# A change to a kernel

A Trainium2 kernel in raw Bass. Each change is traced through the code before it is run; then its result is given, and at the end why.

## The inputs

From the reference program:

~~~python
D_MODEL = 1024
BATCH = 1
SEQ = 256
DEPTH = 1
D_MIX = D_MODEL
D_A = D_MIX // 2
D_B = D_MIX - D_A
HEAD_CH = 64
N_HEADS_A = D_A // HEAD_CH
N_HEADS_B = D_B // HEAD_CH
CONV_A_WIDTH = 3
CONV_B_WIDTH = 31
D_IN = 3 * D_A + 2 * D_B
N_GROUPS = 4
EXPERTS_PER_GROUP = 8
N_EXPERTS = N_GROUPS * EXPERTS_PER_GROUP
TOP_K_IN_GROUP = 2
D_EXPERT = D_MODEL // 2
EPS = 1e-6
DEPTH_2 = 2
CHUNK = 64
HEAD_DIM = 64
H_A = 8
LEFT_CHUNKS = 8
REL_MAX = 256
H_B = 4
H_C = 8
H_IDX = 4
D_IDX = 64
TOPK_MAX = 256
H_X = 4
MEM_LEN = 256
D_FF = -(-8 * D_MODEL // (3 * 256)) * 256
QB = 128
ROPE_THETA = 10000.0
W_A = H_A * HEAD_DIM
W_B = H_B * 2 * HEAD_DIM
W_C = H_C * HEAD_DIM
IN_SPLITS = (W_A, W_A, W_A, W_B, W_B, W_B, W_C, W_C, W_C, H_IDX * D_IDX, D_IDX, H_IDX, 3 * D_MODEL)
N_IN = 3 * W_A + 3 * W_B + 3 * W_C + H_IDX * D_IDX + D_IDX + H_IDX + 3 * D_MODEL
REL_TABLE = CHUNK + REL_MAX
_drawn_inputs = setup_inputs
def setup_inputs(seed=0):
    out = dict(first_inputs(seed))
    for name, value in second_inputs(seed + 1).items():
        if name != "x":
            out[name + "_2"] = value
    return out
def setup_inputs(seed=0):
    import zlib
    import numpy as np
    out = dict(_drawn_inputs(seed))
    spreads = {}
    factors = {'b_route_group': 8.0, 'b_route_expert': 3.048, 'norm_cross_2': 6.014, 'mem_norm_2': 4.153}
    for name, (base, spread) in spreads.items():
        noise = np.random.default_rng([zlib.crc32(name.encode()), seed]).standard_normal(out[name].shape)
        drawn = base * np.exp(spread * noise) if base else spread * noise
        out[name] = __import__('jax').numpy.asarray(drawn.astype(out[name].dtype))
    for name, factor in factors.items():
        out[name] = (out[name] * factor).astype(out[name].dtype)
    return out
~~~

## The kernel

This version passes the check below. Parts that the changes do not touch are left out, as marked.

~~~python
from contextlib import ExitStack
import numpy as np
import concourse.bass as bass
from concourse import mybir
F32 = mybir.dt.float32
F32R = mybir.dt.float32r
I32 = mybir.dt.int32
ALU = mybir.AluOpType
ACT = mybir.ActivationFunctionType
AX = mybir.AxisListType
P = 128
SEQ = 256
D = 1024
KD = D // P
# ... lines 15 to 22 left out
N_EXPERTS = N_GROUPS * PER_GROUP
PAIRS = N_EXPERTS // 2
D_EXPERT = 512
SLOTS = 64
MAX_PASSES = SEQ // SLOTS
# ... lines 28 to 38 left out
RAW = 3
PARTS = 4
LAST_ROWS = 3
PIECE = 4096
# ... lines 43 to 142 left out
def with_splits(work):
# ... lines 144 to 147 left out
    for w in work:
# ... lines 149 to 180 left out
        held = w[0] in ("gates", "probs", "scores", "turn", "apply", "cross_q", "square_b", "sums", "evac", "rope", "index_product", "subln_sums") or (w[0] == "exp" and w[1] >= 24)
# ... lines 182 to 213 left out
        elif kind in ("proj", "proj_v"):
# ... lines 215 to 251 left out
        at[name] = (d, before[d])
        before[d] += 1
def build(nc, x, mem, cst, vec1, vec2, relpad, w_in, w_out, w1, w3, w2, w_in_2, w_up_a, w_up_b, w_up_c,
# ... lines 255 to 264 left out
    with ExitStack() as ctx:
        def sb(name, shape, dt=F32):
            return ctx.enter_context(nc.sbuf_tensor(name, shape, dt))
        def sem(name):
            return ctx.enter_context(nc.semaphore(name))
        def view(t, at, *dims):
            n = int(np.prod(dims))
            ap = t[:, at:at + n]
            if len(dims) == 2:
                return ap.rearrange("p (a b) -> p a b", a=dims[0])
            if len(dims) == 3:
                return ap.rearrange("p (a b c) -> p a b c", a=dims[0], b=dims[1])
            return ap
# ... lines 278 to 286 stand in the diff
        hs = sb("hs", [P, 2 * KD * SEQ])
        consts = sb("consts", [P, N_CONST])
        memT = sb("memT", [P, KD, SEQ])
        std = sb("std", [P, SEQ])
        rstd = sb("rstd", [P, SEQ])
        eps = sb("eps", [P, 1])
        v1 = sb("v1", [P, N_VEC1])
        v2 = sb("v2", [P, N_VEC2])
# ... lines 295 to 297 left out
        with ExitStack() as experts:
            moe_parts = experts.enter_context(nc.sbuf_tensor("moe_parts", [P, 2 * TT * D + TT * 4 * SLOTS + 2 * SEQ + 2 * D], F32R))
        big = sb("big", [P, 24 * SEQ])
        qk = sb("qk", [P, 16 * SEQ])
# ... lines 302 to 312 left out
        rtok = sb("rtok", [P, 16])
# ... lines 314 to 335 left out
        spare = [wp[:, 0:PIECE], hs[:]]
# ... lines 337 to 348 left out
        ysb_at = 0
        ysb_hi, ysb_lo = view(moe_parts, 0, D), view(moe_parts, D, D)
        htok_hi, htok_lo = view(moe_parts, 2 * D, TT, D), view(moe_parts, (2 + TT) * D, TT, D)
# ... lines 352 to 357 stand in the diff
        hid = view(qk, D, D_EXPERT)
        hidT = view(qk, D + D_EXPERT, 4, P)
        xs = outs[:, 0:2].rearrange("p a k n -> p (a k) n")
        gates = view(big, 0, 24, SEQ)
        heads = {n: view(qk, 4 * SEQ * i, 4, SEQ) for i, n in enumerate(("qa", "ka", "qb", "kb"))}
# ... lines 363 to 373 left out
        def small(*dims):
            n = int(np.prod(dims))
            at = used[0]
# ... lines 377 to 393 left out
        rank = small(TT, N_EXPERTS)
        count, most, more = small(2, 1), small(1), small(2, MAX_PASSES)
# ... lines 396 to 401 stand in the diff
        (ident_in, up_half, consts_in, mem_in, squares_a, x_in, vec1_in, vec2_in, turned, sq_ready, sums_done, std_ready,
         dve_chain, pad_ready, conv_a_ready, yb_part, centred, silu_b, y_part, xg_half, x_squares, x_summed, half_done, gate_half,
          sig_half, ua_copied, mem_squares, mem_ready, mix_sums, mix_root, c_squares, b_squares, factor_ready, heads_turned, bank_out,
# ... lines 405 to 411 stand in the diff
         h_hi_ready, h_lo_ready, gates_ready, held, conv_ready, shifted, kx_ready, mixed_ready, silu_ready,
         layer_chain, last_chain, otok_ready, out_done, xg_ready, sums8_ready, tok_ready, xo_bank, gate_ready,
         x_bank, dn_bank, both_ready, squares_x,
         act_ready, gate_scaled, keys_done, last_squares,
         last_sums, last_turned, tok_out_ready) = (sem(n) for n in (
            "ident_in up_half consts_in mem_in squares_a x_in vec1_in vec2_in turned sq_ready sums_done std_ready "
            "dve_chain pad_ready conv_a_ready yb_part centred silu_b y_part xg_half x_squares x_summed half_done gate_half "
            "sig_half ua_copied mem_squares mem_ready mix_sums mix_root c_squares b_squares factor_ready heads_turned bank_out "
# ... lines 420 to 426 stand in the diff
            "h_hi_ready h_lo_ready gates_ready held conv_ready shifted kx_ready mixed_ready silu_ready "
            "layer_chain last_chain otok_ready out_done xg_ready sums8_ready tok_ready xo_bank gate_ready "
            "x_bank dn_bank both_ready squares_x "
            "act_ready gate_scaled keys_done last_squares last_sums last_turned tok_out_ready").split())
        def duo(name):
            return psum[:, seats[name][0], :]
# ... lines 433 to 454 left out
        def rotate(eng, r, l):
# ... lines 456 to 459 left out
            for at in range(0, P, 32):
                eng.dma_start(turned_sines[at:at + 32], sines[at ^ 32:(at ^ 32) + 32]
                              ).then_inc(rot_odd if r % 2 else rot_even, 16)
        def rotation_in(eng, r, l):
            if r % 2:
                eng.wait_ge(rot_odd, (l * 2 + r // 2 + 1) * 64)
# ... lines 466 to 472 stand in the diff
            eng.wait_ge(raw_full[i % RAW], (l * a_layer + so_far) * 16)
        def product_done(eng, i, l):
            if is_split(LAYER_PIECES[i]):
                eng.wait_ge(chunk_used, l * N_CHUNKS + SPLIT_THROUGH[i] + PARTS)
            else:
                eng.wait_ge(direct_done, l * N_DIRECT + DIRECT_THROUGH[i])
        def parts_ready(eng, n, l, before=0):
# ... lines 480 to 483 left out
        def low_part(eng, n, l):
            eng.wait_ge(w_hi_ready, l * N_CHUNKS + n + 1)
            if eng is nc.gpsimd:
                eng.sem_inc(held, 1)
# ... lines 488 to 523 left out
        w1_v, w3_v, w2_v = moe_ap(w1), moe_ap(w3), moe_ap(w2)
# ... lines 525 to 537 left out
        def _(sp):
# ... lines 539 to 565 left out
            def load_w2(q):
                load(q, w2_v, 4, ring_at[2], full_at[2])
            def following(first):
                with sp.Fori(0, PAIRS // 2 - 1) as i:
                    for odd in (1, 0):
                        n = first + i * 2 + (2 - odd)
                        sp.wait_ge(w1_done, n + 1)
                        load_w1(i * 2 + (3 - odd), 1 - odd)
                        sp.wait_ge(w3_done, n + 1)
                        load_w3(i * 2 + (2 - odd))
                        sp.wait_ge(w2_done, n + 1)
                        load_w2(i * 2 + (2 - odd))
# ... lines 578 to 584 stand in the diff
            load_w3(0)
            sp.wait_ge(bank_out, 4)
            load_w2(0)
# ... lines 588 to 595 left out
            n_pass = sp.value_load(passes[0:1, 0:1], min_val=1, max_val=MAX_PASSES)
            n_more = sp.value_load(passes[0:1, 1:2], min_val=0, max_val=MAX_PASSES - 1)
            with sp.If(n_more):
                with sp.Fori(1, n_pass) as p:
                    first = p * PAIRS
                    sp.wait_ge(w1_done, first)
                    load_w1(0, 0)
                    sp.wait_ge(w3_done, first + 1)
                    load_w3(0)
                    sp.wait_ge(w2_done, first + 1)
                    load_w2(0)
                    sp.wait_ge(w1_done, first + 1)
                    load_w1(1, 1)
# ... lines 609 to 616 stand in the diff
                        if l == 0:
                            sp.wait_ge(both_ready, 1)
                        else:
                            sp.wait_ge(h_lo_ready, l * N_FRESH)
                            sp.dma_start(v2[:], vec2[l:l + 1].rearrange("a p n -> (a p) n")).then_inc(vec2_in, 16)
# ... lines 622 to 627 stand in the diff
                        return w[bass.ds(l, 1)].rearrange("a (k p) n -> (a p) k n", p=P)
                    if kind == "in":
                        _, at, n = piece
                        dst, src = view(slot, 0, KD, n), rows(w_in_2, KD)[:, :, at:at + n]
                    elif kind == "up":
                        w = (w_up_a, w_up_b, w_up_c)[piece[1]]
                        dst, src = view(slot, 0, 4, D), rows(w, 4)
                    elif kind == "out":
                        a = piece[1] * HALF
                        dst, src = view(slot, 0, KD, HALF), rows(w_out_2, KD)[:, :, a:a + HALF]
# ... lines 638 to 643 left out
                    elif kind == "gu":
# ... lines 645 to 647 left out
                        sp.dma_start(dst[:, :, 0, :], src[:, :, 0, :]).then_inc(raw_full[j % RAW], 16)
# ... lines 649 to 652 left out
                    sp.dma_start(dst, src).then_inc(raw_full[j % RAW], 16)
# ... lines 654 to 664 left out
        def _(pe):
# ... lines 666 to 692 left out
            def head_sums(name, first):
                enter(pe, name)
                for t in range(TT):
                    for k in range(4):
                        at = (t * 4 + k) * 2
# ... lines 698 to 700 left out
            def head_factors(name, half):
                pe.wait_ge(factor_ready, half + 1)
                enter(pe, name)
                for t in range(TT):
                    for k in range(4):
                        at = (t * 4 + k) * 2
# ... lines 707 to 751 left out
            def layer_sums(which, l):
                at = {"mix": 0, "cross": 1, "ffn": 2}[which]
# ... lines 754 to 794 left out
            def first_project(i, name, l):
# ... lines 796 to 825 left out
                products(3, slice(0, KD), [w_hi], h_lo, KD - 1).then_inc(chunk_used, 1)
# ... lines 827 to 900 left out
            last.then_inc(ranks_done, 1)
            pe.wait_ge(passes_ready, 1)
# ... lines 903 to 908 stand in the diff
                for half, d in enumerate((0, 3)):
                    pe.wait_ge(scat_added, n * 2 + half + 1)
                    g = view(psum[:, d, :], 0, 4, SEQ)
# ... lines 912 to 918 left out
            def turn_weights(pair, duos):
                pe.wait_ge(sel_ready, duos + 1)
# ... lines 921 to 923 left out
                pe.wait_ge(share_ready, duos + 1)
                for e in range(2):
                    rows, expert = slice(e * SLOTS, (e + 1) * SLOTS), pair * 2 + e
                    for t in range(TT):
                        last = mm(psum[rows, 1, SEQ:SEQ + 2], chosen[:, t, expert * SLOTS:(expert + 1) * SLOTS],
                                  share[:, t, expert, :], start=(t == 0), stop=(t == TT - 1),
                                  skip_group_check=True)
                last.then_inc(selT_done, 1)
            def scatter(n, at, half):
                d = (0, 3)[half]
                pe.wait_ge(ysb_ready, n * 2 + half + 1)
                pe.wait_ge(scat_added, n * 2 + half + 1)
                for k in range(4):
                    kk = half * 4 + k
                    for part in (ysb_hi, ysb_lo):
# ... lines 939 to 965 stand in the diff
                    last = pe.transpose(psum[:, 2, f * P:(f + 1) * P], hid[:, f * P:(f + 1) * P], ident)
                last.then_inc(hidT_done, 1)
                scatter(n, 1 - pair, 1)
                if pair == 0:
                    turn_weights(1, duos)
                elif more_follow:
# ... lines 972 to 998 stand in the diff
                    for t in range(TT):
                        last = mm(duo("dn_0")[:, 2 * t:2 * t + 2], sq[:, k, t * P:(t + 1) * P], c("mean_model")[:, 0:2],
                                  start=(k == 0 and t == 0), stop=(k == KD - 1), skip_group_check=True)
# ... lines 1002 to 1009 left out
            def last_banks(l):
                for j in range(4):
                    for o in (2 * j, 2 * j + 1):
                        to = view(duo(f"dn_{o // 4}"), 0, 4, SEQ)[:, o % 4, :]
                        for k in range(KF - LAST_ROWS, KF):
# ... lines 1015 to 1018 left out
                            last = mm(to, lo[:, o, :], act_hi[:, k, :], start=False, stop=(k == KF - 1),
                                      skip_group_check=True)
# ... lines 1021 to 1027 left out
            for l in range(LAYERS):
                for w in WORK:
# ... lines 1030 to 1034 left out
                    elif kind == "proj_v":
                        i, name = w[1], f"p_{w[2]}"
                        enter(pe, name, l)
                        for o in range(4):
# ... lines 1039 to 1041 left out
                            for t in range(TT):
                                to = duo(name)[:, t * 512:(t + 1) * 512]
                                for j in range(2):
# ... lines 1045 to 1048 left out
                                    last = mm(to, h_lo[:, k, tok], hi[:, j, :], start=False, stop=(k == KD - 1),
                                              skip_group_check=True)
                            last.then_inc(chunk_used, 1)
# ... lines 1052 to 1061 left out
                    elif kind == "index_product":
# ... lines 1063 to 1067 left out
                        for h in range(4):
                            cc, r = h // 2, h % 2
                            rows = slice(64 * r, 64 * r + 64)
# ... lines 1071 to 1081 left out
                    elif kind == "scores":
# ... lines 1083 to 1094 left out
                        for r in range(2):
                            rows = slice(64 * r, 64 * r + 64)
# ... lines 1097 to 1099 left out
                    elif kind == "turn":
# ... lines 1101 to 1103 left out
                        at = 0
# ... lines 1105 to 1110 left out
                    elif kind == "apply":
# ... lines 1112 to 1122 left out
                        else:
                            v = vx if ukind == "X" else vals[:, 0]
                            for r in range(2):
                                for kt in range(nt):
                                    at = r * nt + kt
# ... lines 1128 to 1204 left out
                    elif kind == "down":
# ... lines 1206 to 1218 left out
                        for o in range(KD):
                            to = view(duo(f"dn_{o // 4}"), 0, 4, SEQ)[:, o % 4, :]
                            mm(to, hi[:, o, :], act_hi[:, k, :], start=(k == 0 and o % 2 == 0), stop=False,
                               skip_group_check=True)
                            mm(to, hi[:, o, :], act_lo[:, k, :], start=False, stop=False, skip_group_check=True)
                            last = mm(to, lo[:, o, :], act_hi[:, k, :], start=False, stop=(k == KF - 1),
                                      skip_group_check=True)
# ... lines 1226 to 1229 left out
                        else:
                            pe.wait_ge(dn_bank, l * 4 + 4)
                            pe.sem_inc(chunk_used, 1)
        @block.scalar
        def _(act_e):
            nca = nc.scalar
            def f(out_ap, in_ap, func, **kw):
                return nca.activation(out_ap, in_ap, func, **kw)
            def copy(out_ap, in_ap):
                return nca.activation(out_ap, in_ap, ACT.Copy)
            for d in range(DUOS):
                act_e.sem_inc(duo_free[d], 1)
            for half in range(2):
                act_e.wait_ge(xg_half, half + 1)
                copy(xT[:, half * 4:half * 4 + 4, :], view(duo(f"x{half}"), 0, 4, SEQ)).then_inc(free_of(f"x{half}"), 1)
# ... lines 1245 to 1255 left out
            copy(ua[:, :, PAD_A:PAD_A + SEQ], view(duo("win2"), 0, 4, SEQ)).then_inc(free_of("win2"), 1)
            for half in range(2):
                act_e.wait_ge(turned, half + 3)
                copy(mem_raw[:, half * 4:half * 4 + 4, :], view(duo(f"mem{half}"), 0, 4, SEQ)).then_inc(free_of(f"mem{half}"), 1)
# ... lines 1260 to 1273 left out
            for k in range(4):
                act_e.wait_ge(yb_part, k + 1)
                f(yT[:, 4 + k, :], cb[:, k, :], ACT.Silu, bias=g1("ln_b")[:, k:k + 1]).then_inc(silu_b, 1)
# ... lines 1277 to 1302 left out
            n_pass = act_e.value_load(passes[0:1, 0:1], min_val=1, max_val=MAX_PASSES)
            def gathered_tokens(duos):
                for half, d in enumerate((0, 3)):
                    act_e.wait_ge(gathered, duos * 2 + half + 1)
                    copy(xs[:, half * 4:half * 4 + 4, :], view(psum[:, d, :], 0, 4, SEQ)).then_inc(xs_ready, 1)
            def combination(n, pair):
# ... lines 1309 to 1335 stand in the diff
                    if kind == "split":
                        n = w[1]
# ... lines 1338 to 1340 left out
                        act_e.wait_ge(chunk_used, l * N_CHUNKS + PARTS + buffer_user(n) + 1)
                        copy(chunk_part(w_hi, n), chunk_raw(n)).then_inc(w_hi_ready, 1)
                    elif kind == "norm":
                        which = w[1]
# ... lines 1345 to 1350 stand in the diff
                        elif which == "cross":
                            product_done(act_e, 20, l)
                        for k in range(KD):
                            if k % 2 == 0:
                                act_e.wait_ge(x_bank, l * 12 + BANKS[which] + k // 2 + 1)
                            f(h_hi[:, k, :], xT[:, k, :], ACT.Copy, scale=gain[:, k:k + 1]).then_inc(h_hi_ready, 1)
                    elif w == ("square", "mix") and l == 0:
                        for k in range(KD):
                            last = f(sq[:, k, :], xT[:, k, :], ACT.Square, scale=g1("norm_final")[:, k:k + 1])
# ... lines 1360 to 1366 left out
                    elif kind == "root":
                        act_e.wait_ge(sums_done, l * 4 + (1 if w[1] == "mix" else 4))
# ... lines 1369 to 1378 left out
                    elif kind == "proj_v":
# ... lines 1380 to 1382 left out
                        for t in range(TT):
                            last = f(values[name][:, t, :], duo(f"p_{name}")[:, t * HALF:(t + 1) * HALF], ACT.Copy,
                                     scale=tok_mix[:, t:t + 1])
                        last.then_inc(free_of(f"p_{name}"), 1)
                    elif kind == "index_proj":
# ... lines 1388 to 1390 left out
                        copy(score[64:128, :], duo("p_idx")[64:128, 512:768]).then_inc(idx_raw, 1)
                    elif kind == "gates":
                        if w[3] == 3:
# ... lines 1394 to 1396 left out
                            f(part, part, ACT.Tanh, scale=0.5).then_inc(gates_ready, 1)
# ... lines 1398 to 1405 left out
                    elif kind == "turn":
# ... lines 1407 to 1410 left out
                        copy(probsT[:, u % 2, 0:n], duo(f"u_{u}")[:, 0:n]).then_inc(probsT_ready, 1)
# ... lines 1412 to 1462 left out
        def _(v):
# ... lines 1464 to 1492 left out
            def gate_inputs(half):
# ... lines 1494 to 1500 left out
                if half:
                    v.sem_inc(free_of("win0"), 1)
                    v.sem_inc(free_of("win1"), 1)
# ... lines 1504 to 1535 left out
            v.sem_inc(conv_ready, 1)
            convolve(yT[:, 0:4], ua, range(TAPS_A), g1("conv_a"), None, range(4))
            v.wait_ge(mix_sums, 2)
            v.tensor_tensor(cb, cb, spread(duo("ln_mean")[:, 0:SEQ], 4), ALU.subtract).then_inc(centred, 1)
            v.wait_ge(centred, 1)
            v.sem_inc(free_of("ln_mean"), 1)
# ... lines 1542 to 1546 left out
            v.sem_inc(free_of("ln_var"), 1)
            link(v.reciprocal(ln_r, std[:]))
            v.wait_ge(mix_root, 3)
            v.sem_inc(free_of("hs0"), 1)
# ... lines 1551 to 1554 left out
            def head_norm(half):
# ... lines 1556 to 1562 left out
                v.sem_inc(free_of(f"heads{half}"), 1)
# ... lines 1564 to 1571 left out
            v.wait_ge(mix_root, 4)
            v.sem_inc(free_of("hs1"), 1)
# ... lines 1574 to 1579 stand in the diff
            v.tensor_tensor(both[:], g1("norm_final"), g2("norm_mix"), ALU.mult).then_inc(both_ready, 1)
            def token_lows(half):
                for t in range(TT):
                    v.wait_ge(htok_hi_ready, half * TT + t + 1)
                    part = slice(half * 64, half * 64 + 64)
                    v.tensor_tensor(htok_lo[:, t, :].rearrange("q (k p) -> q k p", k=KD)[:, :, part],
                                    duo(f"tok{t}")[:, half * 512:half * 512 + 512].rearrange("q (p k) -> q k p", k=KD),
                                    htok_hi[:, t, :].rearrange("q (k p) -> q k p", k=KD)[:, :, part].bitcast(F32),
                                    ALU.subtract).then_inc(htok_ready, 1)
# ... lines 1589 to 1598 left out
            v.sem_inc(free_of("wout1"), 1)
# ... lines 1600 to 1619 left out
            v.tensor_tensor(gexp, lg, bc(gmax, G), ALU.subtract).then_inc(gneg_ready, 1)
# ... lines 1621 to 1630 left out
            v.tensor_tensor(d12, m2, m1, ALU.subtract).then_inc(d12_ready, 1)
# ... lines 1632 to 1641 left out
            for t in range(TT):
                v.sem_inc(free_of(f"tok{t}"), 1)
# ... lines 1644 to 1647 left out
            v.sem_inc(free_of("wout0"), 1)
# ... lines 1649 to 1663 left out
            v.sem_inc(scat_added, 2)
# ... lines 1665 to 1674 left out
            link(v.tensor_tensor(wsum, wsum, fc, ALU.add))
            link(v.tensor_tensor(combine.rearrange("p (t g) e -> p t g e", t=TT), gone4,
# ... lines 1677 to 1691 stand in the diff
                                       psum[:, 1, 512:1024].rearrange("s (p f) -> s f p", f=4), slot_norm[:, pair:pair + 1],
                                       silu1.rearrange("s (p f) -> s f p", f=4), ALU.mult, ALU.mult).then_inc(hid_ready, 1)
                add_scattered(n)
                if pair == 0 and more_follow:
# ... lines 1696 to 1706 stand in the diff
                        turn(q, p * PAIRS + q * 2 + pair, p * (PAIRS // 2) + q, pair, True)
                for pair in range(2):
                    turn(PAIRS // 2 - 1, p * PAIRS + (PAIRS - 2 + pair), p * (PAIRS // 2) + (PAIRS // 2 - 1), pair, False)
                v.tensor_scalar(rank, rank, -float(SLOTS), None, ALU.add).then_inc(shifted, 1)
                v.wait_ge(shifted, p + 1)
                v.wait_ge(selT_done, p * PAIRS + (PAIRS + 1))
                choose(0)
                weigh(0, p * (PAIRS // 2) + PAIRS // 2)
            link, linked = linker(v, layer_chain)
            def add_bank(which, j, l):
                if which == "mix" and l == 0:
                    source = psum[:, (0, 3)[j // 2], (j % 2) * 512:(j % 2) * 512 + 512]
                    v.wait_ge(scat_done, n_pass * (PAIRS * 2) + (j // 2 + 1))
                elif which == "mix":
                    source = duo(f"dn_{j // 2}")[:, (j % 2) * 512:(j % 2) * 512 + 512]
                    v.wait_ge(dn_bank, (l - 1) * 4 + j + 1)
                elif which == "cross":
                    source = duo(f"out_{j // 2}")[:, (j % 2) * 512:(j % 2) * 512 + 512]
                    v.wait_ge(chunk_used, l * N_CHUNKS + PARTS + SPLIT_THROUGH[19 + j // 2] - 2 + 2 * (j % 2))
                else:
                    source = duo(f"xo_{j // 2}")[:, (j % 2) * 512:(j % 2) * 512 + 512]
                    v.wait_ge(xo_bank, l * 4 + j + 1)
                part = xT[:, 2 * j:2 * j + 2, :]
                v.tensor_tensor(part, part, source.rearrange("p (k n) -> p k n", k=2), ALU.add).then_inc(x_bank, 1)
                if j % 2:
                    v.wait_ge(x_bank, l * 12 + BANKS[which] + j + 1)
                    if which == "mix" and l == 0:
                        v.sem_inc(scat_added, 1)
                    else:
                        name = {"mix": "dn", "cross": "out", "ffn": "xo"}[which]
                        v.sem_inc(free_of(f"{name}_{j // 2}"), 1)
            for l in range(LAYERS):
                for w in WORK_SPLIT:
# ... lines 1740 to 1743 left out
                    elif w == ("tree", "mix") and l == 0:
# ... lines 1745 to 1750 left out
                            v.scalar_tensor_tensor(sums8[:], sums_x, EPS, sums_z, ALU.mult, ALU.add).then_inc(sums8_ready, 1)
                    elif kind == "tree":
# ... lines 1753 to 1760 stand in the diff
                        gain = mix_gain(l) if which == "mix" else g2(f"norm_{which}")
                        v.wait_ge(h_hi_ready, l * N_FRESH + FRESH[which] + k + 1)
                        v.scalar_tensor_tensor(h_lo[:, k, :], xT[:, k, :], gain[:, k:k + 1], h_hi[:, k, :].bitcast(F32),
                                               ALU.mult, ALU.subtract).then_inc(h_lo_ready, 1)
                    elif w == ("sums", "cross"):
                        v.wait_ge(std_ready, l * 4 + 3)
                        v.sem_inc(free_of("l_cross"), 1)
                        link(v.reciprocal(tok_cross, tok_std[:, 0:4:2]))
                    elif kind == "root":
                        v.wait_ge(std_ready, l * 4 + (1 if w[1] == "mix" else 4))
                        v.sem_inc(free_of(f"l_{w[1]}"), 1)
# ... lines 1772 to 1804 left out
                    elif kind == "gates" and w[3] % 2:
                        i, g, half = w[1], w[2], w[3] // 2
                        name = "g_0" if g < 2 else "g_2"
                        v.wait_ge(chunk_used, l * N_CHUNKS + SPLIT_THROUGH[i] + PARTS - 2 + 2 * half)
# ... lines 1809 to 1811 left out
                        if half and g in (1, 5):
                            v.wait_ge(gate_scaled, (l * 6 + g) * 2 + 2)
                            v.sem_inc(free_of(name), 1)
# ... lines 1815 to 1923 left out
                    elif kind == "gate_up":
                        i = w[2]
                        product_done(v, w[1], l)
                        scale = rstd[:].unsqueeze(1).broadcast_to([P, 2, SEQ])
# ... lines 1928 to 1955 left out
def constants():
# ... lines 1957 to 1964 left out
    turn = np.zeros((P, P), f)
# ... lines 1966 to 1979 left out
def kernel(x, norm_mix_g, w_in, conv_a_w, conv_b_w, conv_b_bias, ln_b_g, ln_b_b, beta_a, beta_b, w_out,
# ... lines 1981 to 1986 left out
    def cols(a):
# ... lines 1988 to 1990 left out
    def rows(a):
# ... lines 1992 to 2020 left out
~~~

## The check

Each version is built for the chip and then run in the instruction-level simulator with its race detector on. The run must end, and the outputs must be finite and agree with the reference within bounds. A version can fail by a data race, a semaphore race, a deadlock, NaN or inf, wrong values, a read of memory that it has not written, or a refusal by the build. The simulator fills memory that was never written with NaN and refuses most reads of bytes that still belong to an earlier tile.

## Change 1, to the kernel above

~~~diff
--- before.py
+++ after.py
@@ -278,9 +278,10 @@
         psum = ctx.enter_context(nc.psum_tensor("psum", [P, DUOS, DUO], F32))
         with ExitStack() as first_block:
             ring = first_block.enter_context(nc.sbuf_tensor("ring", [P, RING, PIECE], F32))
-        raw = sb("raw", [P, RAW, PIECE])
+        raw_a = sb("raw_a", [P, RAW - 1, PIECE])
+        w_lo = sb("w_lo", [P, PARTS, KD * P], F32R)
         w_hi = sb("w_hi", [P, PARTS, KD * P], F32R)
-        w_lo = sb("w_lo", [P, PARTS, KD * P], F32R)
+        raw_b = sb("raw_b", [P, PIECE])
         h_hi = sb("h_hi", [P, KD, SEQ], F32R)
         h_lo = sb("h_lo", [P, KD, SEQ], F32R)
         xT = sb("xT", [P, KD, SEQ])
@@ -352,6 +353,7 @@
         sel_at = (2 + 2 * TT) * D
         sel = view(moe_parts, sel_at, TT, 4 * SLOTS)
         selT = view(moe_parts, sel_at + TT * 4 * SLOTS, 2, SEQ)
+        early = view(qk, 2 * D + D_EXPERT, D_EXPERT)
         slot_share, slot_norm = rtok[:, 12:16:2], rtok[:, 13:16:2]
         share = view(qiT.rearrange("p k n -> p (k n)"), 0, TT, 4 * 2).rearrange("p t (e c) -> p t e c", c=2)
         silu1 = view(qk, 2 * D, D_EXPERT)
@@ -396,6 +398,7 @@
         ring_full = [sem(f"ring_full{i}") for i in range(RING)]
         moe_full = [sem(f"moe_full{i}") for i in range(RING)]
         spare_full = [sem(f"spare_full{i}") for i in range(2)]
+        late_full = [sem(f"late_full{i}") for i in range(2)]
         duo_free = [sem(f"duo_free{i}") for i in range(DUOS)]
         piece_done = sem("piece_done")
         raw_full = [sem(f"raw_full{i}") for i in range(RAW)]
@@ -405,7 +408,7 @@
           x_new, hf_ready, f_squares, tok_turned, tok_sums, tok_r_ready,
          logits_done, gexp_ready, gneg_ready, d12_ready, e12_ready, member_ready, ranks_done, passes_ready,
          sel_ready, share_ready, gathered, xs_ready, selT_done, selT_ready, htok_hi_ready, htok_ready, w1_done, w3_done, silu1_ready, hid_ready, hidT_done, hidT_ready,
-         w2_done, ysb_hi_ready, ysb_ready, scat_done, scat_added,
+         w2_done, w2_part, early_copied, ysb_hi_ready, ysb_ready, scat_done, scat_added,
          lam_dot, lam_exp, rot_even, rot_odd, rope_tmp, rope_ready, idx_raw, wi_turned, idx_done, relu_ready, selneg_ready,
          scores_done, rowmax_ready, exp_ready, probs_ready, probsT_done, probsT_ready, attn_done, subln_ready,
          direct_done, chunk_used, w_hi_ready, w_lo_ready, w_lo_pool_ready, act_hi_ready, act_lo_ready, h_half,
@@ -420,7 +423,7 @@
             "x_new hf_ready f_squares tok_turned tok_sums tok_r_ready "
             "logits_done gexp_ready gneg_ready d12_ready e12_ready member_ready ranks_done passes_ready "
             "sel_ready share_ready gathered xs_ready selT_done selT_ready htok_hi_ready htok_ready w1_done w3_done silu1_ready hid_ready hidT_done hidT_ready "
-            "w2_done ysb_hi_ready ysb_ready scat_done scat_added "
+            "w2_done w2_part early_copied ysb_hi_ready ysb_ready scat_done scat_added "
             "lam_dot lam_exp rot_even rot_odd rope_tmp rope_ready idx_raw wi_turned idx_done relu_ready selneg_ready "
             "scores_done rowmax_ready exp_ready probs_ready probsT_done probsT_ready attn_done subln_ready "
             "direct_done chunk_used w_hi_ready w_lo_ready w_lo_pool_ready act_hi_ready act_lo_ready h_half "
@@ -466,7 +469,7 @@
             else:
                 eng.wait_ge(rot_even, (l * 3 + r // 2 + 1) * 64)
         def raw_of(i):
-            return raw[:, i % RAW, :]
+            return raw_a[:, i % RAW, :] if i % RAW < RAW - 1 else raw_b[:]
         def raw_arrived(eng, i, l):
             so_far = sum(LOADS[j] for j in range(i % RAW, i + 1, RAW))
             a_layer = sum(LOADS[j] for j in range(i % RAW, N_LAYER, RAW))
@@ -578,7 +581,11 @@
                 sp.wait_ge(w3_done, first + PAIRS)
                 load_w3(PAIRS - 1)
                 sp.wait_ge(w2_done, first + PAIRS)
-                load_w2(PAIRS - 1)
+                for part in range(2):
+                    for e in range(2):
+                        f = slice(2 * part, 2 * part + 2)
+                        sp.dma_start(view(ring[:, 4 + e, :], 0, 4, D)[:, f, :], w2_v[2 * PAIRS - 2 + e, :, f, :]
+                                     ).then_inc(late_full[part], 16)
             done_piece(sp, 1)
             load_w1(0, 0)
             done_piece(sp, 3)
@@ -609,8 +616,6 @@
                     following(first)
             sp.wait_ge(w1_done, n_pass * PAIRS + 1)
             sp.sem_inc(held, 1)
-            sp.wait_ge(w3_done, n_pass * PAIRS + 1)
-            sp.sem_inc(held, 1)
             for l in range(LAYERS):
                 for j, piece in enumerate(LAYER_PIECES):
                     if j == 0:
@@ -622,6 +627,9 @@
                         window = bass.AP(relpad.tensor, l * (8 * REL_ROW), [[1, P], [REL_ROW, 8], [1, SEQ]])
                         sp.dma_start(win[:], window).then_inc(vec2_in, 16)
                     raw_free(sp, j, l)
+                    if l == 0 and j == RAW - 1:
+                        sp.sem_inc(held, 1)
+                        sp.wait_ge(w2_done, n_pass * PAIRS + 1)
                     slot = raw_of(j)
                     kind = piece[0]
                     def rows(w, k):
@@ -903,6 +911,7 @@
             n_pass = pe.value_load(passes[0:1, 0:1], min_val=1, max_val=MAX_PASSES)
             for credit in (w1_done, w3_done, w2_done):
                 pe.sem_inc(credit, 1)
+            pe.sem_inc(chunk_used, PARTS)
             pe.wait_ge(htok_ready, 2 * TT)
             def gather(n, duos):
                 pe.wait_ge(sel_ready, duos + 1)
@@ -939,27 +948,35 @@
                         last = mm(view(psum[:, d, :], 0, 4, SEQ)[:, k, :], part[:, kk * P:(kk + 1) * P], selT[:, at, :],
                                   start=(part is ysb_hi), stop=(part is ysb_lo))
                 last.then_inc(scat_done, 1)
-            def turn(n, duos, pair, more_follow):
+            def expand(places, pair, d, bank):
+                for k in range(KD):
+                    for e in range(2):
+                        rows = slice(e * SLOTS, (e + 1) * SLOTS)
+                        cols = slice(pair * P + e * SLOTS, pair * P + (e + 1) * SLOTS)
+                        last = mm(psum[rows, d, bank * 512:bank * 512 + 512], xs[:, k, cols],
+                                  view(places[e], 0, KD, D_EXPERT)[:, k, :],
+                                  start=(k == 0), stop=(k == KD - 1), skip_group_check=True)
+                return last
+            def first_weights(duos, pair, d, bank):
+                for e in range(2):
+                    if pair == 0:
+                        pe.wait_ge(moe_full[e], duos * 16 + 16)
+                    else:
+                        pe.wait_ge(spare_full[e], duos * 16 + 16)
+                places = spare if pair else [ring[:, 0, :], ring[:, 1, :]]
+                expand(places, pair, d, bank).then_inc(w1_done, 1)
+            def turn(n, p, duos, loads, pair, more_follow):
                 if pair == 0:
                     pe.wait_ge(xs_ready, duos * 2 + 2)
                 pe.wait_ge(selT_ready, n + 2)
-                for at, bank, done in ((0, 0, w1_done), (2, 1, w3_done)):
-                    places = [ring[:, at, :], ring[:, at + 1, :]] if at or pair == 0 else spare
-                    for e in range(2):
-                        if at:
-                            pe.wait_ge(moe_full[at + e], n * 16 + 16)
-                        elif pair == 0:
-                            pe.wait_ge(moe_full[e], duos * 16 + 16)
-                        else:
-                            pe.wait_ge(spare_full[e], duos * 16 + 16)
-                    for k in range(KD):
-                        for e in range(2):
-                            rows = slice(e * SLOTS, (e + 1) * SLOTS)
-                            cols = slice(pair * P + e * SLOTS, pair * P + (e + 1) * SLOTS)
-                            last = mm(psum[rows, 1, bank * 512:bank * 512 + 512], xs[:, k, cols],
-                                      view(places[e], 0, KD, D_EXPERT)[:, k, :],
-                                      start=(k == 0), stop=(k == KD - 1), skip_group_check=True)
-                    last.then_inc(done, 1)
+                if pair == 0 or more_follow:
+                    first_weights(duos, pair, 1, 0)
+                if pair == 0 and not more_follow:
+                    pe.wait_ge(ysb_ready, n * 2 + 2)
+                    first_weights(duos, 1, 2, 1)
+                for e in range(2):
+                    pe.wait_ge(moe_full[2 + e], n * 16 + 16)
+                expand([ring[:, 2, :], ring[:, 3, :]], pair, 1, 1).then_inc(w3_done, 1)
                 scatter(n, 1 - pair, 0)
                 pe.wait_ge(hid_ready, n + 1)
                 for f in range(4):
@@ -972,27 +989,41 @@
                     gather(n + 1, duos + 1)
                     turn_weights(0, duos + 1)
                 pe.wait_ge(hidT_ready, n + 1)
-                for e in range(2):
-                    pe.wait_ge(moe_full[4 + e], n * 16 + 16)
-                for f in range(4):
-                    for half in range(2):
+                if pair == 0 and not more_follow:
+                    pe.wait_ge(early_copied, p + 1)
+                def contract(half, fs):
+                    for f in fs:
                         for e in range(2):
                             rows = slice(e * SLOTS, (e + 1) * SLOTS)
                             last = mm(psum[rows, 2, half * 512:half * 512 + 512], hidT[:, f, rows],
                                       view(ring[:, 4 + e, :], 0, 4, D)[:, f, half * 512:half * 512 + 512],
                                       start=(f == 0), stop=(f == 3), skip_group_check=True)
-                last.then_inc(w2_done, 1)
+                    return last
+                if pair == 0 or more_follow:
+                    for e in range(2):
+                        pe.wait_ge(moe_full[4 + e], loads * 16 + 16)
+                    for f in range(4):
+                        for half in range(2):
+                            last = contract(half, [f])
+                    last.then_inc(w2_done, 1)
+                else:
+                    pe.wait_ge(late_full[0], p * 32 + 32)
+                    for half in range(2):
+                        contract(half, (0, 1))
+                    pe.wait_ge(late_full[1], p * 32 + 32)
+                    contract(0, (2, 3)).then_inc(w2_part, 1)
+                    contract(1, (2, 3)).then_inc(w2_done, 1)
             with pe.Fori(0, n_pass) as p:
                 gather(p * PAIRS, p * (PAIRS // 2))
                 turn_weights(0, p * (PAIRS // 2))
                 with pe.Fori(0, PAIRS // 2 - 1) as q:
                     for pair in range(2):
-                        turn(p * PAIRS + q * 2 + pair, p * (PAIRS // 2) + q, pair, True)
+                        turn(p * PAIRS + q * 2 + pair, p, p * (PAIRS // 2) + q, p * (PAIRS - 1) + q * 2 + pair, pair, True)
                 for pair in range(2):
-                    turn(p * PAIRS + (PAIRS - 2 + pair), p * (PAIRS // 2) + (PAIRS // 2 - 1), pair, False)
+                    turn(p * PAIRS + (PAIRS - 2 + pair), p, p * (PAIRS // 2) + (PAIRS // 2 - 1), p * (PAIRS - 1) + (PAIRS - 2),
+                         pair, False)
             for half in range(2):
                 scatter(n_pass * PAIRS, 1, half)
-            pe.sem_inc(chunk_used, PARTS)
             def last_tokens(j):
                 pe.wait_ge(last_squares, j + 1)
                 for k in (2 * j, 2 * j + 1):
@@ -1309,27 +1340,37 @@
                 act_e.wait_ge(selT_done, n + 2)
                 copy(selT[:, pair, :], psum[:, 1, 0:SEQ])
                 copy(rtok[:, 12 + 2 * pair:14 + 2 * pair], psum[:, 1, SEQ:SEQ + 2]).then_inc(selT_ready, 1)
-            def turn(n, duos, pair, more_follow):
-                act_e.wait_ge(w1_done, n + 2)
-                f(silu1, psum[:, 1, 0:512], ACT.Silu, scale=slot_norm[:, pair:pair + 1]).then_inc(silu1_ready, 1)
+            def outputs(half, pair):
+                part = slice(half * 512, half * 512 + 512)
+                f(ysb_hi[:, part], psum[:, 2, part], ACT.Copy, scale=slot_share[:, pair:pair + 1]).then_inc(ysb_hi_ready, 1)
+            def turn(n, p, duos, pair, more_follow):
+                act_e.wait_ge(w2_done, n + 1)
+                for half in range(2):
+                    outputs(half, 1 - pair)
+                if pair == 0 or more_follow:
+                    act_e.wait_ge(w1_done, n + 2)
+                    f(silu1, psum[:, 1, 0:512], ACT.Silu, scale=slot_norm[:, pair:pair + 1]).then_inc(silu1_ready, 1)
+                else:
+                    act_e.wait_ge(early_copied, p + 1)
+                    act_e.wait_ge(selT_ready, n + 2)
+                    f(silu1, early, ACT.Silu, scale=slot_norm[:, pair:pair + 1]).then_inc(silu1_ready, 1)
+                if pair == 0 and not more_follow:
+                    act_e.wait_ge(w1_done, n + 3)
+                    copy(early, psum[:, 2, 512:1024]).then_inc(early_copied, 1)
                 act_e.wait_ge(hidT_done, n + 1)
                 copy(hidT, view(psum[:, 2, 0:512], 0, 4, P)).then_inc(hidT_ready, 1)
                 if pair == 1 and more_follow:
                     gathered_tokens(duos + 1)
                 if pair == 0 or more_follow:
                     combination(n + 1, 1 - pair)
-                act_e.wait_ge(w2_done, n + 2)
-                for half in range(2):
-                    part = slice(half * 512, half * 512 + 512)
-                    f(ysb_hi[:, part], psum[:, 2, part], ACT.Copy, scale=slot_share[:, pair:pair + 1]).then_inc(ysb_hi_ready, 1)
             with act_e.Fori(0, n_pass) as p:
                 gathered_tokens(p * (PAIRS // 2))
                 combination(p * PAIRS, 0)
                 with act_e.Fori(0, PAIRS // 2 - 1) as q:
                     for pair in range(2):
-                        turn(p * PAIRS + q * 2 + pair, p * (PAIRS // 2) + q, pair, True)
+                        turn(p * PAIRS + q * 2 + pair, p, p * (PAIRS // 2) + q, pair, True)
                 for pair in range(2):
-                    turn(p * PAIRS + (PAIRS - 2 + pair), p * (PAIRS // 2) + (PAIRS // 2 - 1), pair, False)
+                    turn(p * PAIRS + (PAIRS - 2 + pair), p, p * (PAIRS // 2) + (PAIRS // 2 - 1), pair, False)
             for l in range(LAYERS):
                 for w in WORK_SPLIT:
                     kind = w[0]
@@ -1345,6 +1386,10 @@
                         gain = mix_gain(l) if which == "mix" else g2(f"norm_{which}")
                         if which == "mix":
                             if l == 0:
+                                act_e.wait_ge(w2_part, n_pass)
+                                outputs(0, 1)
+                                act_e.wait_ge(w2_done, n_pass * PAIRS + 1)
+                                outputs(1, 1)
                                 act_e.wait_ge(both_ready, 1)
                             else:
                                 act_e.wait_ge(vec2_in, l * 32 + 32)
@@ -1574,6 +1619,7 @@
             v.reciprocal(roots[:, 1, :], roots[:, 1, :]).then_inc(factor_ready, 1)
             v.wait_ge(silu_b, 4)
             head_norm(1)
+            v.memset(slot_share[:, 1:2], 0.0)
             v.memset(selT[:, 1, :].bitcast(F32), 0.0).then_inc(selT_ready, 1)
             v.sem_inc(selT_done, 1)
             v.wait_ge(vec2_in, 16)
@@ -1677,15 +1723,20 @@
                                  wsum.unsqueeze(2).broadcast_to(by_group), ALU.mult))
             v.tensor_copy(share[:, :, :, 1], tok_ffn.unsqueeze(2).broadcast_to([P, TT, 4]))
             weigh(0, 0)
-            for half in range(2):
-                v.memset(view(moe_parts, ysb_at, 2, D)[:, :, half * 512:half * 512 + 512].bitcast(F32), 0.0).then_inc(ysb_ready, 1)
             n_pass = v.value_load(passes[0:1, 0:1], min_val=1, max_val=MAX_PASSES)
             def add_scattered(n):
                 for half, d in enumerate((0, 3)):
                     v.wait_ge(scat_done, n * 2 + half + 1)
                     part = xT[:, half * 4:half * 4 + 4, :]
                     v.tensor_tensor(part, part, view(psum[:, d, :], 0, 4, SEQ), ALU.add).then_inc(scat_added, 1)
+            def output_lows(n, pair):
+                for half in range(2):
+                    part = slice(half * 512, half * 512 + 512)
+                    v.wait_ge(ysb_hi_ready, n * 2 + half + 1)
+                    v.scalar_tensor_tensor(ysb_lo[:, part], psum[:, 2, part], slot_share[:, pair:pair + 1],
+                                           ysb_hi[:, part].bitcast(F32), ALU.mult, ALU.subtract).then_inc(ysb_ready, 1)
             def turn(q, n, duos, pair, more_follow):
+                output_lows(n, 1 - pair)
                 v.wait_ge(silu1_ready, n + 1)
                 v.wait_ge(w3_done, n + 2)
                 v.scalar_tensor_tensor(hid.rearrange("s (f p) -> s f p", f=4),
@@ -1696,11 +1747,6 @@
                     v.wait_ge(selT_done, n + 3)
                     choose(q + 1)
                     weigh(q + 1, duos + 1)
-                for half in range(2):
-                    part = slice(half * 512, half * 512 + 512)
-                    v.wait_ge(ysb_hi_ready, n * 2 + half + 1)
-                    v.scalar_tensor_tensor(ysb_lo[:, part], psum[:, 2, part], slot_share[:, pair:pair + 1],
-                                           ysb_hi[:, part].bitcast(F32), ALU.mult, ALU.subtract).then_inc(ysb_ready, 1)
             with v.Fori(0, n_pass) as p:
                 with v.Fori(0, PAIRS // 2 - 1) as q:
                     for pair in range(2):
@@ -1753,8 +1799,13 @@
                         v.wait_ge(sq_ready, l * 4 + {"mix": 1, "cross": 3, "ffn": 4}[w[1]])
                         halved(sq, sums8[:]).then_inc(sums8_ready, 1)
                     elif kind == "x_bank":
-                        add_bank(w[1], w[2], l)
+                        if w[1] != "mix" or l:
+                            add_bank(w[1], w[2], l)
                     elif w == ("norm", "mix"):
+                        if l == 0:
+                            output_lows(n_pass * PAIRS, 1)
+                            for j in range(4):
+                                add_bank("mix", j, l)
                         v.wait_ge(vec2_in, l * 32 + 32)
                     elif kind == "h_low":
                         which, k = w[1], w[2]
~~~

### Trace

1. Diff by hunk.
   - `raw` becomes `raw_a` and `raw_b`, with `w_lo` moved ahead of `w_hi`.
   - `early` is a new view of `qk`. New semaphores are `late_full`, `w2_part` and `early_copied`. `raw_of` follows the split.
   - SP loads the last w2 pair in two halves on `late_full`. It loses its final `w3_done` wait and gains a `w2_done` wait at `j == RAW - 1`.
   - PE moves `sem_inc(chunk_used, PARTS)` ahead of the expert loop. It computes pair 15's first product inside turn 14, into duo 2 bank 1, and splits the last w2 product.
   - ACT and DVE move the output evacuation from the end of turn n to the start of turn n+1, with the final one in `norm`/`mix`. The zeroing of `ysb` becomes a zeroed `slot_share[:, 1:2]`. The layer-0 mix `add_bank` moves to `norm`.

2. Memory overlay. `ring` is released before the next allocations, so they share its bytes in 16 KiB slots. Old order: `raw` on slots 0-2, `w_hi` on 3, `w_lo` on 4, `h_hi`/`h_lo` on 5. New order: `raw_a` on 0-1 (2 x 16384 bytes), `w_lo` on 2 (4 x 1024 x 4 = 16384), `w_hi` on 3, `raw_b` on 4, `h_hi` and `h_lo` on 5. The total is unchanged.

3. Slots 0-1: does SP overwrite w1 too soon? SP waits `w1_done >= n_pass*16+1`. `w1_done` has a credit of 1. Turns 0 to 13 add one each, turn 14 adds two, turn 15 none, giving 17 for one pass. The 17th is pair 15's product, which reads `spare`, and the slot 0-1 product of turn 14 precedes it on PE. Matmuls complete in program order by the Trainium skill's TensorE page, so slots 0-1 are free.

4. Slot 4: piece 2 goes to `raw_b`. `sp.wait_ge(w2_done, n_pass * PAIRS + 1)` stands before its DMA, and `w2_done` reaches 17 only with `contract(1, (2, 3)).then_inc(w2_done, 1)`, the last read. The moved `sem_inc(held, 1)` keeps that counter's total, and no printed line waits on it.

5. Slots 2-3: with the credit given early, `chunk_used` no longer guards `w_hi` against w3. ACT reaches any layer split only after its last turn, which waits `hidT_done`. Those transposes follow w3 on PE. So `w_hi` is written after the last w3 read, and `w_lo` follows through `w_hi_ready`. This closes without `chunk_used`. Slot 5: `h_hi` is written after ACT's `wait_ge(w2_done, n_pass * PAIRS + 1)`, and `h_lo` after `h_hi_ready`.

6. w2 load counts. Each pass uses `moe_full[4+e]` for pairs 0 to 14, 15 loads, and PE waits `loads*16+16` with `loads = p*15 + k`. For k = 0, 7, 14 in pass 0 this is 16, 128, 240; pass 1 starts at 256. The last pair uses `late_full[part]`, two DMAs of 16 a pass, waited as `p*32+32`. Only full totals are waited. The next pass's `load_w2(0)` waits `w2_done >= first+1`, after both halves.

7. Can turn 14 deadlock waiting for `spare`? In `following`, i = 6, odd = 0 issues `load_w1(15, 1)` after `w1_done >= first+15`, reached in turn 13, and ahead of w3(14) and w2(14). PE also waits `ysb_ready >= 2n+2`. That comes from DVE's `output_lows(n)`, fed by ACT `outputs`, which needs only `w2_done >= n+1` from turn 13. ACT then waits `w1_done >= n+3`: 16 after the first product, 17 after the second, with n = 14. No cycle appears. In the next pass `load_w1(0,0)` waits `first` (turn 14's slot-0 read) and `load_w1(1,1)` waits `first+1` (the spare read). Both match.

8. PSUM duo 2 in turn 14. The early product writes bank 1 after both halves were evacuated. ACT copies bank 1 while PE transposes into bank 0, which are different banks. `contract` writes bank 1 only after `early_copied >= p+1`. In turn 15 ACT reads `early` behind its own `early_copied` wait and `selT_ready >= n+2`, which is 17 after `combination(15)`. `early` spans `qk` columns 2560-3071, beside `silu1` at 2048-2559, and is inside 4096 columns. Other views of `qk` in left-out lines cannot be checked.

9. The split last product. `contract(0, (0,1))`, `contract(1, (0,1))`, then f 2-3 for each bank. `start` occurs once per bank and row half, and row halves 0-63 and 64-127 are separate quadrants, so neither clears the other's bits. ACT reads bank 0 after `w2_part` while PE finishes bank 1.

10. The first turn. `outputs(half, 1)` multiplies whatever duo 2 holds by a zero share. NaN there would survive. `win2`, the x and mem banks and `tok` are full 1024-column uses before this point, but the seat table is left out, so full coverage of duo 2 is probable rather than printed. Is the zero ordered? The DVE memset precedes the increment of `selT_ready`, and ACT passes `w2_done >= 1` only after PE's credit, which follows `passes_ready`. ACT also passed `selT_done >= 2` after `share_ready` from `weigh(0,0)`. Nothing printed writes column 14 of `rtok` in between. So `ysb_hi` and `ysb_lo` become zero in place of the removed memsets, and `ysb_ready` reaches 2, as those memsets gave.

11. Overwrites across turns. ACT writes `ysb_hi` for turn n after `w2_done >= n+1`, which follows both scatters of turn n-1. `combination(n+1, 1-pair)` overwrites that pair's share after `hidT_done(n)`, itself after DVE's `output_lows(n)` through `hid_ready`. PE's transposes into bank 0 wait on the same `hid_ready`. These hold for n = 0, 7 and 15.

12. The tail: ACT `norm` waits `w2_part >= n_pass`, makes half 0, then half 1. DVE runs `output_lows(n_pass*16, 1)`; PE scatters; DVE's `add_bank` waits `scat_done`; ACT's `norm` loop waits `x_bank`. ACT issues `outputs` before that wait, so there is no cycle. Could a `square` item come before `norm`? Its printed loop reads `xT` with no wait of its own shown, which fits a place after `norm`; `WORK` itself is left out. PE leaves the block only after both `ysb_ready` waits, so layer products cannot meet duo 2 readers.

13. SP now reaches the `j == 0` DMAs, `win` among them, before w3 ends. The address of `win` is left out, so no fault can be shown there.

14. Weighing: no printed line yields a fault. Remaining doubts are stale duo 2 content in turn 0, the unseen place of `win` and the other views of `qk`. The riskiest new access is `w_hi` over ring slot 3 after the early `chunk_used` credit, closed by ACT's `act_e.wait_ge(hidT_done, n + 1)`. The forecast is a pass.

Verdict before the run: it passes the check (chance of passing: 77 in 100).

### Result

The version passed the check.

## Why change 1 passed

A near version failed with a data race:

~~~text
RaceCondition: Single-core race (core 0)
READ(rtok) without proper synchronization with prior op WRITE(rtok) which is Activation instruction #144, but this READ is only synchronized with Activation instructions through #142.
Prior Instruction I-9746 : ACT Activation out=[dt.float32@rtok_set+14:[[16, 128], [1, 2]]] in=[dt.float32@psum_set+1280:[[4096, 128], [1, 2]], 0, 1, 0] func=ActivationFunctionType.Copy  update:S[selT_ready]++1
Current Instruction I-9750 : ACT Activation out=[dt.float32@qk_set+2048:[[4096, 128], [1, 512]]] in=[dt.float32@qk_set+2560:[[4096, 128], [1, 512]], 0, dt.float32@rtok_set+15:[[16, 128], [2, 1]], 0] func=ActivationFunctionType.Silu  update:S[silu1_ready]++1
~~~

From that version to this one (the hunks that bear on the fault; 3 others are left out):

~~~diff
--- before.py
+++ after.py
@@ -1343,5 +1344,5 @@
                 part = slice(half * 512, half * 512 + 512)
                 f(ysb_hi[:, part], psum[:, 2, part], ACT.Copy, scale=slot_share[:, pair:pair + 1]).then_inc(ysb_hi_ready, 1)
-            def turn(n, duos, pair, more_follow):
+            def turn(n, p, duos, pair, more_follow):
                 act_e.wait_ge(w2_done, n + 1)
                 for half in range(2):
@@ -1351,4 +1352,6 @@
                     f(silu1, psum[:, 1, 0:512], ACT.Silu, scale=slot_norm[:, pair:pair + 1]).then_inc(silu1_ready, 1)
                 else:
+                    act_e.wait_ge(early_copied, p + 1)
+                    act_e.wait_ge(selT_ready, n + 2)
                     f(silu1, early, ACT.Silu, scale=slot_norm[:, pair:pair + 1]).then_inc(silu1_ready, 1)
                 if pair == 0 and not more_follow:
@@ -1366,7 +1369,7 @@
                 with act_e.Fori(0, PAIRS // 2 - 1) as q:
                     for pair in range(2):
-                        turn(p * PAIRS + q * 2 + pair, p * (PAIRS // 2) + q, pair, True)
+                        turn(p * PAIRS + q * 2 + pair, p, p * (PAIRS // 2) + q, pair, True)
                 for pair in range(2):
-                    turn(p * PAIRS + (PAIRS - 2 + pair), p * (PAIRS // 2) + (PAIRS // 2 - 1), pair, False)
+                    turn(p * PAIRS + (PAIRS - 2 + pair), p, p * (PAIRS // 2) + (PAIRS // 2 - 1), pair, False)
             for l in range(LAYERS):
                 for w in WORK_SPLIT:
~~~

The delicate spot is turn 15, where ACT reads `early` with `scale=slot_norm[:, pair:pair + 1]`, column 15 of `rtok`. `combination(15, 1)`, called in turn 14, writes columns 14 and 15.

In the other turns `act_e.wait_ge(w1_done, n + 2)` orders that read: PE passes `pe.wait_ge(selT_ready, n + 2)` before the product that increments `w1_done`. The kernel before the change had this chain in every turn. Turn 15 loses it, because its first product was issued in turn 14. There `w2_done >= 16` proves only that PE had passed `selT_ready >= 16`; column 15 needs 17 in pass 0: one memset, `combination(0)`, then fifteen more.

The message names this pair: ACT #144 writes `rtok` from +14 and increments `selT_ready`; I-9750 reads `rtok` at +15 with input `qk` +2560, which is `early`, synchronized only through #142. The passing version adds `act_e.wait_ge(selT_ready, n + 2)`. The added `early_copied` wait repeats an order already held: turn 14's contraction waits on it before its `w2_done`.

The deciding rule comes from the message: program order on ACT does not order a read after a write. The Trainium skill's VectorE page measures such stale scalars between two consecutive instructions, a ScalarE accumulator output among them; here the two activations of `outputs` stand between. Whether the near version reads stale values on a chip was not run.

The trace in hindsight. The forecast was right. Step 8 decided it: ACT reads `early` behind `selT_ready >= n+2`, "which is 17 after `combination(15)`", exactly the wait that the near version lacks. It closed the order without saying why `w1_done` no longer served.

Recounting gives 17 for `w1_done` and `w2_done` in one pass, 240 for the w2 wait at k = 14, 32 per half on `late_full`, and 30 for `ysb_ready` in turn 14.

Step 10's coverage of duo 2, step 12's place of `square`, step 8's other `qk` views and step 13's `win` rested on left-out lines. The pass settles these for the simulator.

To carry over. When a product is issued a turn early, list what its old semaphore wait also ordered on the consumer, per-partition scale operands included, and find a wait for each, even if the same engine wrote them.
